# A change to a kernel

A Trainium2 kernel in raw Bass. Each change is traced through the code before it is run; then its result is given, and at the end why.

## The inputs

From the reference program:

~~~python
D_MODEL = 1024
BATCH = 1
SEQ = 1024
DEPTH = 2
DEC_BATCH = 8
DEC_SEQ = 8
PAST_LEN = 8192
PAGE_SIZE = 128
N_EVEN = (DEPTH + 1) // 2
N_ODD = DEPTH // 2
HEAD_DIM = 64
SB_HEADS = 8
SB_WIDTH = SB_HEADS * HEAD_DIM
SB_BLOCK = 128
SSM_WIDTH = D_MODEL // 2
SSM_GROUP = 16
SSM_GROUPS = SSM_WIDTH // SSM_GROUP
SSM_STATE = 64
DIL_PATTERNS = ((128, 1), (512, 4), (2048, 16))
DIL_HEADS = 4
DIL_WIDTH = DIL_HEADS * HEAD_DIM
DIL_BLOCK = 128
ML_HEADS = 4
ML_HEAD_DIM = 128
ML_WIDTH = ML_HEADS * ML_HEAD_DIM
ML_CHUNK = 64
D_FF = 4 * D_MODEL
ROPE_THETA = 10000.0
LN_EPS = 1e-5
DN_ALPHA = (2 * DEPTH) ** 0.25
DN_BETA = (8 * DEPTH) ** -0.25
EVEN_IN = 3 * SB_WIDTH + SSM_WIDTH
EVEN_OUT = SB_WIDTH + SSM_WIDTH
ODD_IN = 3 * len(DIL_PATTERNS) * DIL_WIDTH + 4 * ML_WIDTH + 2 * ML_HEADS
ODD_OUT = DIL_WIDTH + ML_WIDTH
kernel_name = "hybrid_sb_s5_dilated_mlstm_step"
~~~

The reference program's inputs, by name, type and shape:

~~~text
x_prompt: float32 [1, 1024, 1024]
x_sample: float32 [8, 8, 1024]
cache_sb_kv: float32 [1, 640, 128, 2, 8, 64]
state_ssm: float32 [1, 8, 2, 32, 64]
cache_dil0_kv: float32 [1, 8, 128, 2, 4, 64]
cache_dil1_kv: float32 [1, 8, 512, 2, 4, 64]
cache_dil2_kv: float32 [1, 8, 2048, 2, 4, 64]
state_mlstm_c: float32 [1, 8, 4, 128, 128]
state_mlstm_n: float32 [1, 8, 4, 128]
state_mlstm_m: float32 [1, 8, 4]
page_table: int32 [8, 64]
w_in_even: float32 [1, 1024, 2048]
w_out_even: float32 [1, 1024, 1024]
sb_bias: float32 [1, 8]
ssm_lambda_re: float32 [1, 32, 64]
ssm_lambda_im: float32 [1, 32, 64]
ssm_log_dt: float32 [1, 32]
ssm_b_re: float32 [1, 32, 64, 16]
ssm_b_im: float32 [1, 32, 64, 16]
ssm_c_re: float32 [1, 32, 16, 64]
ssm_c_im: float32 [1, 32, 16, 64]
ssm_d: float32 [1, 32, 16]
ssm_w_glu: float32 [1, 512, 512]
w_in_odd: float32 [1, 1024, 4360]
w_out_odd: float32 [1, 768, 1024]
mlstm_b_if: float32 [1, 2, 4]
ln_mix_g: float32 [2, 1024]
ln_mix_b: float32 [2, 1024]
ln_ffn_g: float32 [2, 1024]
ln_ffn_b: float32 [2, 1024]
ffn_w1: float32 [2, 1024, 4096]
ffn_w2: float32 [2, 4096, 1024]
~~~

## The kernel

This version passes the check below. Parts that the changes do not touch are left out, as marked.

~~~python
from contextlib import ExitStack
import numpy as np
import concourse.bass as bass
import concourse.mybir as mybir
F32 = mybir.dt.float32
I32 = mybir.dt.int32
F32R = mybir.dt.float32r
ALU = mybir.AluOpType
ACT = mybir.ActivationFunctionType
AX = mybir.AxisListType
P = 128
SEQ = 1024
DB, DS = 8, 8
NSMP = DB * DS
NT = SEQ + NSMP
D = 1024
KD = D // P
# ... lines 18 to 29 left out
def next_left(nc):
    return (nc._sbuf_addr_for_side("left") + 31) // 32 * 32
class Kernel:
    def __init__(self, nc, io, ctx):
        self.nc, self.io, self.ctx = nc, io, ctx
        self.ident = ctx.enter_context(nc.sbuf_tensor("ident", [P, P], F32))
        self.eps = ctx.enter_context(nc.sbuf_tensor("eps", [P, 1], F32))
        self.sems, self.late = [], []
        self.x = self.xT = None
        self.x_given = [io["x_prompt"][0, t * P:(t + 1) * P, :] for t in range(TT - 1)] + [io["x_sample"].rearrange("b s d -> (b s) d")]
# ... lines 40 to 44 left out
        self.xT = ctx.enter_context(self.nc.sbuf_tensor(name, [P, KD, NT], F32))
    def high_xT(self, name):
        return self.nc.alloc_sbuf_tensor_at(name, [P, KD, NT], F32R, offset=self.xT_at)
    def sem(self, name):
        self.sems.append(self.nc.alloc_semaphore(name))
        return self.sems[-1]
    def late_sem(self, name, value):
        sem = self.nc.alloc_semaphore(name)
# ... lines 53 to 58 left out
class HighWeights:
    def __init__(self, raw_at, first, second):
        self.raw_at, self.pieces = raw_at, (first, second)
    def part(self, k):
        half = self.pieces[0].shape[1]
        return self.pieces[k // half][:, k % half, :]
class Ahead:
    def __init__(self, K, name, shape, source, side="right", at=None):
        self.K, self.source, self.ctx = K, source, ExitStack()
        if at is None:
            self.w = self.ctx.enter_context(K.nc.sbuf_tensor(name, shape, F32, side=side))
        else:
            self.w = K.nc.alloc_sbuf_tensor_at(name, shape, F32, offset=at)
        self.ready = K.nc.alloc_semaphore(name + "_ld")
# ... lines 73 to 75 left out
    def close(self):
        self.ctx.close()
        self.K.sems.append(self.ready)
# ... lines 79 to 83 left out
    def __init__(self, eng, sem, base=0):
        self.eng, self.sem, self.n, self.base = eng, sem, 0, base
# ... lines 86 to 94 left out
    nc, io = K.nc, K.io
# ... lines 96 to 99 left out
        sb = lambda name, shape, dt=F32: ctx.enter_context(nc.sbuf_tensor("pe_" + name, shape, dt))
# ... lines 101 to 107 left out
        raw_at, high_at = [base, base + half, qT_at, uT_at], [base + 2 * half, base + 3 * half, qT_at + half, uT_at + half]
        raw, wL, wH = ([at(f"{n}{i}", places[i], dt) for i in range(4)] for n, places, dt in (("raw", raw_at, F32), ("wl", raw_at, F32R), ("wh", high_at, F32R)))
        kn, pad = sb("kn", [P, 2, 512]), sb("pad", [P, NTP - NT])
        banks = [ctx.enter_context(nc.psum_tensor(f"pe_b{i}", [P, 512], F32)) for i in range(NB)]
        turn_b = [ctx.enter_context(nc.psum_tensor(f"pe_t{i}", [P, 4, P], F32)) for i in range(2)]
        x_loaded, w_loaded = [K.sem(f"pe_x{i}") for i in range(RING)], [K.sem(f"pe_w{i}") for i in range(4)]
        ident_loaded, turned, x_high, x_low, padded = (K.sem("pe_" + n) for n in ("id", "trn", "xh", "xl", "pad"))
        w_high, w_low, done, v_stored, const_set = (K.sem("pe_" + n) for n in ("wh", "wl", "done", "vst", "const"))
# ... lines 116 to 121 left out
        units = [(s, "v", t, 0, HALF) for t in range(TT) for s in range(2)]
# ... lines 123 to 143 left out
        def high_tile(a, t):
            r = rows_of(t)
            for h in range(2):
                a.wait_ge(turned, 2 * t + h + 1)
                a.activation(xH[:, 4 * h:4 * h + 4, t * P:t * P + r], turn_b[h][:, :, 0:r], ACT.Copy).then_inc(x_high, 1)
        def low_tile(v, t):
            r = rows_of(t)
            for h in range(2):
                f, cols = slice(4 * h, 4 * h + 4), slice(t * P, t * P + r)
                v.wait_ge(x_high, 2 * t + h + 1)
                v.tensor_tensor(xL[:, f, cols], turn_b[h][:, :, 0:r], xH[:, f, cols].bitcast(F32), ALU.subtract).then_inc(x_low, 1)
# ... lines 155 to 298 left out
    def __init__(self, K, ctx):
        self.K = K
        sb = lambda name, shape, dt=F32: ctx.enter_context(K.nc.sbuf_tensor("si_" + name, shape, dt, side="right"))
        self.table = sb("table", [1, DB * NPAGES], I32)
        self.bias, self.mask = sb("bias", [P, 1]), sb("mask", [P, 2, 4, NSMP])
        self.hmask, self.sel = sb("hmask", [P, 2, P]), sb("sel", [P, 4, 2 * DS])
        self.table_loaded, self.loaded, self.cleared = K.sem("si_tab"), K.sem("si_ld"), K.sem("si_clr")
        self.kv_loaded = [[K.sem(f"si_kv{i}_{b}") for b in range(2)] for i in range(SLOTS)]
        self.cache = K.io["cache_sb_kv"][0].rearrange("n (p r) c h d -> n p r (c h d)", r=2)
        self.kv = []
# ... lines 309 to 316 left out
        io = self.K.io
# ... lines 318 to 351 left out
def stick_both(K, T, I, factors):
    nc, io = K.nc, K.io
    blocks = prompt_blocks()
    NB, NU, CH = len(blocks), 2 * len(blocks), PIECE * P
    with ExitStack() as ctx:
        sb = lambda name, shape, dt=F32: ctx.enter_context(nc.sbuf_tensor("ss_" + name, shape, dt))
        newacc = sb("newacc", [P, 4, P])
        places = [next_left(nc)]
# ... lines 360 to 367 left out
        kv, kv_loaded, bias, mask, hmask, sel = I.kv, I.kv_loaded, I.bias, I.mask, I.hmask, I.sel
# ... lines 369 to 385 left out
        to = ctx.enter_context(nc.psum_tensor("ss_to", [P, 512], F32))
        op = to[:, CH:CH + P]
        S = {n: K.sem("ss_" + n) for n in (
            "set", "qbd", "zn", "dve", "wn", "wnt", "wntc", "pvn", "newacc", "k_turned", "logits",
            "share", "kept", "summed", "weights", "w_turned", "wT_ready", "pv_done", "om", "sel", "out", "znc", "nkept", "nsh")}
# ... lines 391 to 570 left out
                def weigh(g):
                    v.wait_ge(S["share"], g + 1)
                    if g >= 1:
                        v.wait_ge(S["w_turned"], g)
                    v.tensor_tensor(w[:, :, :, :], z[:, :].rearrange("p (a q r) -> p r q a", a=2, r=2),
                                    left[:, g % 2, 1:2 * PAGE + 1].rearrange("p (a q r) -> p r q a", a=2, r=2), ALU.mult).then_inc(S["weights"], 1)
# ... lines 577 to 803 left out
GELU_A, GELU_B = 0.044715, 2 * (2 / np.pi) ** 0.5
LC = DS
NCH = SEQ // LC
NC = NCH + DB
QUARTER = 4
LAGS = [(0, 3), (3, 3), (6, 2)]
class SpaceInputs:
    def __init__(self, K, ctx):
        self.K = K
        sb = lambda name, shape: ctx.enter_context(K.nc.sbuf_tensor("s5i_" + name, shape, F32, side="right"))
        self.lam, self.ldt, self.ssm_d = sb("lam", [P, 2, SJ]), sb("ldt", [P, SJ]), sb("d", [P, 4])
        self.bn = sb("bn", [P, 2, SJ, SC])
        self.loaded = K.nc.alloc_semaphore("s5i_ld")
    LOADS = 7
    def load(self, sp):
        io, ld = self.K.io, self.loaded
        flat = lambda n: io[n][0].rearrange("g p -> (g p)").rearrange("(j p) -> p j", p=P)
        with self.K.nc.allow_non_contiguous_dma(reason="small"):
# ... lines 822 to 829 left out
class SpaceFactors:
    def __init__(self, K, I, ctx):
        self.K, self.I = K, I
        sb = lambda name, shape: ctx.enter_context(K.nc.sbuf_tensor("s5f_" + name, shape, F32, side="right"))
        self.cf, self.pw = sb("cf", [P, 24, SJ]), sb("pw", [P, 2, LC + 1, SJ])
        self.bb, self.tmpb = sb("bb", [P, 2, SJ, SC]), sb("tmpb", [P, SJ, SC])
        self.m8 = self.cf[:, 3, :]
        self.dt_set, self.lrdt_set, self.mag_set, self.red_set, self.trig_set, self.own = (
            K.sem("s5f_" + n) for n in ("dt", "lrdt", "mag", "red", "trig", "own"))
        self.pad_own, self.pad_zero = K.sem("s5f_pad"), K.sem("s5f_pz")
        self.c_loaded, self.h0_loaded = K.nc.alloc_semaphore("s5f_cld"), K.nc.alloc_semaphore("s5f_h0ld")
# ... lines 841 to 845 left out
        io = self.K.io
        with self.K.nc.allow_non_contiguous_dma(reason="small"):
# ... lines 848 to 889 left out
        a.activation(m8, lrdt, ACT.Exp, scale=float(LC)).then_inc(self.mag_set, 1)
# ... lines 891 to 895 left out
    def vector(self, v):
# ... lines 897 to 902 left out
        tt = lambda o, x, y, op: step(v.tensor_tensor(o, x, y, op))
# ... lines 904 to 974 left out
        while m < NCH:
            nj = min(SJ, QUARTER * NCH // m)
            for j in range(0, SJ, nj):
# ... lines 978 to 987 left out
                tt(E[:, 1, js, m:2 * m], ta, tb_, ALU.add)
                yield
            m *= 2
def state_space(K, T, I, F):
    nc, io = K.nc, K.io
    uT = T["uT"]
    K.sems.extend([I.loaded, F.c_loaded, F.h0_loaded])
    with ExitStack() as ctx:
# ... lines 996 to 1007 stand in the diff
        tiny = F.tmpb[:, :, :].rearrange("p j c -> p (j c)").rearrange("p (r j b) -> p r j b", r=2, j=SJ)
        CA = x_flat[:, 0:2 * LC * SJ * 2 * SC].rearrange("p (r t j c) -> p r t j c", r=2, t=LC, j=SJ)
        ring = K.x[:, TT - 1, :].rearrange("p (a n) -> p a n", a=2)
        h0n, cn = F.h0n, F.cn
        outs = work[0:2 * DB, 0, 0:SJ * P].rearrange("p (j s) -> p j s", j=SJ)
        X = flat2(T["kT"][:, :, :]).rearrange("p (r j k) -> p r j k", r=2, j=SJ)
        H = flat2(T["v"][:, :, :])[:, 0:2 * SJ * NC].rearrange("p (r j k) -> p r j k", r=2, j=SJ)
        W = LC * SJ * SC
# ... lines 1016 to 1020 left out
        banks = [ctx.enter_context(nc.psum_tensor(f"s5_b{i}", [P, 512], F32)) for i in range(8)]
        xb, kb, tb = banks[0:4], banks[4:6], banks[6:8]
        y_set = [banks[4:7], banks[0:3]]
        S = {n: K.sem("s5_" + n) for n in ("padz", "kz", "caz", "own",
                                           "cturn", "cS", "hturn", "h0", "wturn", "bT", "kd", "KT", "xd", "xc", "cat", "ca",
                                           "tapped", "rin", "pin", "scan", "pback", "Hset", "Hn", "yd", "yc", "lastr", "fin", "fturn", "osem", "sto")}
        pw, m8, E = F.pw, F.m8, F.E
        halves = [(SS * a, slice(SC * a, SC * a + SC)) for a in range(2)]
        with nc.Block() as block:
            @block.sync
            def _(sp):
                sp.wait_ge(S["tapped"], 1)
                sp.dma_start(wg[:, :, :], io["ssm_w_glu"][0].rearrange("(k p) n -> p k n", p=P)).then_inc(wg_loaded, 16)
                sp.wait_ge(S["osem"], 5)
# ... lines 1035 to 1049 left out
            def _(a):
# ... lines 1051 to 1055 left out
                for r in range(2):
                    a.wait_ge(S["cturn"], r + 1)
                    for lo, cols in halves:
                        src = tb[r][lo:lo + SS, :].rearrange("p (j c) -> p j c", c=2 * SC)[:, :, cols]
                        for dst in (cS[lo:lo + SS, r], cpad[lo:lo + SS, r, :, cols]):
                            a.activation(dst, src, ACT.Copy, scale=1.0 if r == 0 else -1.0).then_inc(S["cS"], 1)
# ... lines 1062 to 1064 left out
                a.activation(h0[:, 1], src[:, 1], ACT.Copy, scale=-1.0).then_inc(S["h0"], 1)
# ... lines 1066 to 1078 left out
                for q in range(4):
                    a.wait_ge(S["xd"], q + 1)
                    for jj in range(4):
# ... lines 1082 to 1090 stand in the diff
                step = Chain(v, own)
                tt = lambda o, x, y, op: step(v.tensor_tensor(o, x, y, op))
                ts = lambda o, x, s1, s2, o1, o2=None: step(v.tensor_scalar(o, x, s1, s2, o1, o2) if o2 is not None else v.tensor_scalar(o, x, s1, None, o1))
# ... lines 1094 to 1096 left out
                def output_weights():
                    ap1 = lambda r: pw[:, r, 1:LC + 1, :].unsqueeze(3).to_broadcast([P, LC, SJ, SC])
# ... lines 1099 to 1111 left out
                def forward(q):
# ... lines 1113 to 1134 left out
                def back(q):
# ... lines 1136 to 1148 left out
                def keep(q):
                    u = by_chunk(uT, q)
                    for n, (t0, nt) in enumerate(LAGS):
                        v.wait_ge(S["yd"], 3 * q + n + 1)
                        v.scalar_tensor_tensor(u[:, t0:t0 + nt, :], u[:, t0:t0 + nt, :], I.ssm_d[:, q:q + 1],
                                               y_set[q % 2][n][:, 0:nt * NC].rearrange("p (t k) -> p t k", k=NC),
                                               ALU.mult, ALU.add).then_inc(S["yc"], 1)
                def sample_finals():
                    wide8 = lambda r: pw[:, r, LC, :].unsqueeze(2).to_broadcast([P, SJ, DB])
                    xs = lambda r: X[:, r, :, NCH:NC]
# ... lines 1159 to 1161 left out
                    tt(b_, h0[:, 1], wide8(1), ALU.mult)
                    tt(a_, a_, b_, ALU.add)
                    tt(finals[:, :, :, 0], a_, xs(0), ALU.add)
                    beside(v.tensor_tensor(a_, h0[:, 0], wide8(1), ALU.mult))
                    tt(b_, h0[:, 1], wide8(0), ALU.mult)
# ... lines 1167 to 1182 stand in the diff
                for r in range(2):
                    for q in range(4):
                        mm = pe.transpose(tb[r][:, q * P:(q + 1) * P], cn[:, r, q].rearrange("p a b -> p (a b)"), K.ident[:, :])
# ... lines 1186 to 1208 left out
                tokens = lambda q: by_chunk(uT, q)
# ... lines 1210 to 1220 left out
                def taps(q):
                    if q == 1:
                        pe.wait_ge(S["xc"], 16)
                    if q >= 2:
                        pe.wait_ge(S["yc"], 3 * (q - 1))
                    pe.wait_ge(S["KT"], 8)
                    pe.wait_ge(S["cS"], 8)
                    for n, (t0, nt) in enumerate(LAGS):
                        for lag in range(t0 + nt):
                            t = max(lag, t0)
                            mm = pe.matmul(y_set[q % 2][n][:, (t - t0) * NC:nt * NC], KT[:, lag, q, :], tokens(q)[:, t - lag:t0 + nt - lag, :],
                                      start=(lag == 0), stop=False, skip_group_check=True)
                    return mm
                def outputs(q):
                    pe.wait_ge(S["Hn"], q + 1)
                    pe.wait_ge(S["ca"], 1)
                    for n, (t0, nt) in enumerate(LAGS):
                        for t in range(nt):
                            for r in range(2):
                                for jj in range(4):
                                    lo = 2 * SC * jj
                                    mm = pe.matmul(y_set[q % 2][n][lo:lo + 2 * SC, t * NC:(t + 1) * NC], CA[:, r, t0 + t, 4 * q + jj, :],
                                                   H[:, r, 4 * q + jj, :], start=False, stop=(t == nt - 1 and r == 1), skip_group_check=True)
                        mm.then_inc(S["yd"], 1)
                for q in range(4):
                    states(q)
                taps(0)
                taps(1)
# ... lines 1249 to 1280 stand in the diff
        places = lambda x, s: x[:, tokens(s)].rearrange("p (t k) -> p t k", k=NC)
        with nc.Block() as block:
            @block.sync
            def _(sp):
                sp.wait_ge(T["stored"], 48)
                ahead.start(sp)
            @block.vector
# ... lines 1288 to 1338 stand in the diff
        gb, given_gb = sb("gb", [P, 2, D]), sb("ggb", [P, 2, D]) if given else None
        stats, agg, std, rstd = sb("stats", [P, TT, 2, 6]), sb("agg", [P, TT, 2]), sb("std", [P, TT]), sb("rstd", [P, TT])
# ... lines 1341 to 1348 stand in the diff
        centred, scaled, normed, turned, high, split = (K.sem(f"{tag}_{n}") for n in ("cen", "scl", "nrm", "trn", "high", "low"))
        with nc.Block() as block:
            @block.sync
            def _(sp):
                def load(t):
                    sp.dma_start(K.x[0:rows_of(t), t, :], residual[t]).then_inc(x_loaded[t], 16)
                load(0)
                if given:
                    for n in range(2):
                        sp.dma_start(given_gb[:, n, :], given[n].partition_broadcast(P)).then_inc(given_loaded, 16)
                sp.dma_start(gb[:, 0, :], gain.partition_broadcast(P)).then_inc(gb_loaded, 16)
                sp.dma_start(gb[:, 1, :], bias.partition_broadcast(P)).then_inc(gb_loaded, 16)
# ... lines 1361 to 1367 left out
            def _(pe):
                def project(t):
                    r = rows_of(t)
                    for c in range(2):
                        u = 2 * t + c
                        if u >= 4:
# ... lines 1374 to 1386 stand in the diff
                        mm.then_inc(done, 1)
                def turn(t):
                    r = rows_of(t)
# ... lines 1390 to 1398 left out
                if high_w is None:
                    pe.wait_ge(weights.ready, 16)
                def early(u):
# ... lines 1402 to 1404 left out
                    unit_of_up(pe, out_b[(u + 2) % 4], u, ahead.high, ahead.low, high_part, low).then_inc(ahead.early, 1)
                for t in range(TT + LAG):
# ... lines 1407 to 1410 left out
                    if t == TT - 1:
                        pe.wait_ge(ahead.low_set, 1)
# ... lines 1413 to 1418 left out
            def _(v):
                step = Chain(v, steps)
                def add(t):
# ... lines 1422 to 1428 left out
                    for c in range(2):
                        cols = slice(c * 512, (c + 1) * 512)
                        v.wait_ge(done, 2 * t + c + 1)
# ... lines 1432 to 1450 left out
                def split_low(t):
                    r = rows_of(t)
                    for h in range(2):
                        v.wait_ge(high, 2 * t + h + 1)
                        f, cols = slice(4 * h, 4 * h + 4), slice(t * P, t * P + r)
                        v.tensor_tensor(low[:, f, cols], turn_b[(2 * t + h) % 4][:, :, 0:r], high_part[:, f, cols].bitcast(F32),
# ... lines 1457 to 1471 stand in the diff
                for t in range(TT + LAG):
                    if high_w and t + 2 < TT:
                        low_tile(t + 2)
# ... lines 1475 to 1490 left out
            @block.scalar
            def _(a):
                def high_tile(t):
# ... lines 1494 to 1503 stand in the diff
                    if high_w and t + 2 < TT:
                        high_tile(t + 2)
                    if t < TT:
                        r = rows_of(t)
                        a.wait_ge(agg_ready, t + 1)
                        a.activation(std[0:r, t:t + 1], agg[0:r, t, 1:2], ACT.Sqrt, bias=K.eps[0:r, :]).then_inc(std_ready, 1)
                    if t >= LAG:
                        s = t - LAG
                        r = rows_of(s)
                        for h in range(2):
                            u = 2 * s + h
                            a.wait_ge(turned, u + 1)
                            if h == 0:
                                a.wait_ge(done, 2 * s + 2)
                            a.activation(high_part[:, 4 * h:4 * h + 4, s * P:s * P + r], turn_b[u % 4][:, :, 0:r], ACT.Copy).then_inc(high, 1)
                    if t == 5:
                        ahead.set_high(a)
FC = 256
# ... lines 1522 to 1526 left out
def unit_of_up(pe, bank, u, w_high, w_low, xH, xL):
    (n0, nn), fs = THIRDS[u // KF], slice(u % KF * P, (u % KF + 1) * P)
    for k in range(KD):
        x_high, x_low = xH[:, k, n0:n0 + nn], xL[:, k, n0:n0 + nn]
# ... lines 1531 to 1533 left out
def feed_forward(K, tag, layer, xH, xL, first_w1, gain, bias, rows, behind=None):
    nc, io = K.nc, K.io
# ... lines 1536 to 1539 left out
    HSLOTS = 3
    with ExitStack() as ctx:
        sb = lambda name, shape, dt=F32: ctx.enter_context(nc.sbuf_tensor(f"{tag}_{name}", shape, dt))
        raw, loaded = first_w1.w, first_w1.ready
# ... lines 1544 to 1570 left out
        AFTER, PAIR = 3, NFC - 2
# ... lines 1572 to 1595 left out
        with nc.Block() as block:
# ... lines 1597 to 1635 left out
            def _(pe):
# ... lines 1637 to 1650 left out
                def go_down(i, c):
# ... lines 1652 to 1654 left out
                    for u in range(DOWN):
                        ts, cs = slice(u // 2 * P, (u // 2 + 1) * P), slice(u % 2 * 512, (u % 2 + 1) * 512)
# ... lines 1657 to 1664 left out
                def part_of_sum(u, s):
                    high_w, low_w = ((w2h, w2l), (last_w2h, last_w2l))[s]
                    ts, cs = slice(u // 2 * P, (u // 2 + 1) * P), slice(u % 2 * 512, (u % 2 + 1) * 512)
# ... lines 1668 to 1670 left out
                    for k in range(KF):
                        if u < DOWN - 2:
                            out, high, low = bank[:, :], hh[:, s, k, ts], hl[:, s, k, ts]
                        else:
                            out, high, low = bank[0:NSMP, :], hh[:, s, k, SEQ:NT], hh[:, s, k, NT:NTP]
# ... lines 1676 to 1928 left out
    def __init__(self, K, G, g, weights, wh, wl, xh, xl, first_xh, first_xl):
        at = lambda name, shape, offset: K.nc.alloc_sbuf_tensor_at(f"db{g}_{name}", shape, F32R, offset=offset)
        self.K, self.g, self.weights = K, g, weights
        self.wh, self.wl = at("wh", [P, KD, 2 * DW], wh), at("wl", [P, KD, 2 * DW], wl)
        self.xh, self.xl = ([at(f"{n}{i}", [P, KD, P], places[i]) for i in range(2)] for n, places in (("xh", xh), ("xl", xl)))
        self.first_xh, self.first_xl = at("xhf", [P, KD, P], first_xh), at("xlf", [P, KD, P], first_xl)
        self.x_high, self.x_split = (K.nc.alloc_semaphore(f"db{g}_{n}") for n in ("xh", "xs"))
    def count_pieces(self):
        self.w_high, self.w_split = (self.K.sem(f"db{self.g}_{n}") for n in ("wh", "ws"))
# ... lines 1938 to 1943 left out
    def high_tile(self, a, t):
        r = rows_of(t)
        a.activation(self.high(t)[:, :, 0:r], self.given(t), ACT.Copy).then_inc(self.x_high, 1)
    def low_tile(self, v, t):
        r = rows_of(t)
        v.wait_ge(self.x_high, t + 1)
        v.tensor_tensor(self.low(t)[:, :, 0:r], self.given(t), self.high(t)[:, :, 0:r].bitcast(F32), ALU.subtract).then_inc(self.x_split, 1)
    def high_piece(self, a, k):
        a.wait_ge(self.weights.ready, 16)
        a.activation(self.wh[:, k, :], self.weights.w[:, k, :], ACT.Copy).then_inc(self.w_high, 1)
    def low_piece(self, v, k):
        v.wait_ge(self.w_high, k + 1)
        v.tensor_tensor(self.wl[:, k, :], self.weights.w[:, k, :], self.wh[:, k, :].bitcast(F32), ALU.subtract).then_inc(self.w_split, 1)
    def close(self):
        self.K.sems.extend([self.x_high, self.x_split])
class FirstGroup:
    def __init__(self, K, G, weights, ahead, second):
        self.K, self.G, self.weights, self.ahead, self.second = K, G, weights, ahead, second
# ... lines 1962 to 1978 left out
        K, G, nc = self.K, self.G, self.K.nc
# ... lines 1980 to 1983 left out
        raw = G["dead_at"]
        self.w, self.wl, self.wh = self.weights.w, at("wl", [P, KD, 2 * DW], raw, F32R), at("wh", [P, KD, 2 * DW], raw + 4 * tile, F32R)
        self.xh = [at(f"xh{i}", [P, KD, P], offset, F32R) for i, offset in enumerate((raw + 8 * tile, places["w2"]))]
# ... lines 1987 to 2025 left out
        r, xh, xl = rows_of(t), self.xh[t % 2], self.xl[t % 2]
# ... lines 2027 to 2037 left out
        r, xh, xl = rows_of(t), self.xh[t % 2], self.xl[t % 2]
# ... lines 2039 to 2070 left out
    def low_tile(self, v, t):
        r = rows_of(t)
        v.wait_ge(self.x_high, t + 1)
        v.tensor_tensor(self.xl[t % 2][:, :, 0:r], self.given(t), self.xh[t % 2][:, :, 0:r].bitcast(F32), ALU.subtract).then_inc(self.x_split, 1)
# ... lines 2075 to 2112 left out
    def high_tile(self, a, t):
        r = rows_of(t)
        if t >= 2:
            a.wait_ge(self.v_done, t - 1)
        a.activation(self.xh[t % 2][:, :, 0:r], self.given(t), ACT.Copy).then_inc(self.x_high, 1)
# ... lines 2118 to 2139 left out
def dilated_both(K, G, g, weights, ahead, own, following, first):
    nc, io = K.nc, K.io
# ... lines 2142 to 2147 left out
    before = [tile_tokens(g - 1, t).start >= tile_step(g - 1) for t in range(NTL)]
    with ExitStack() as ctx:
        sb = lambda name, shape: ctx.enter_context(nc.sbuf_tensor(tag + name, shape, F32))
        ps = lambda name, shape: ctx.enter_context(nc.psum_tensor(f"{tag}ps_{name}", shape, F32))
# ... lines 2152 to 2159 left out
        wh, wl = own.wh, own.wl
# ... lines 2161 to 2177 left out
        x_split, w_split = own.x_split, own.w_split
# ... lines 2179 to 2401 left out
                def high_tile(t):
                    if t >= 2:
                        a.wait_ge(v_done, t - 1)
                    own.high_tile(a, t)
# ... lines 2406 to 2440 left out
        mm = pe.matmul(bank[:, 0:nn], w[:, k, at:at + P], xT[:, k, n0:n0 + nn], start=(k == 0), stop=(k == KD - 1))
# ... lines 2442 to 2444 left out
    nc, io = K.nc, K.io
# ... lines 2446 to 2453 left out
        sb = lambda name, shape: ctx.enter_context(nc.sbuf_tensor(tag + name, shape, F32))
# ... lines 2455 to 2460 left out
        banks = [ps(f"r{i}", [P, 512]) for i in range(4)]
# ... lines 2462 to 2470 left out
        gs, before, end_m, ends, one, m_out, wo = (row(n, [MH, NSMP]) for n in ("gs", "bf", "em", "ends", "one", "mo", "wo"))
# ... lines 2472 to 2714 left out
def dilated_combine(K, tag, oT, lse, cT, slices, beside=None):
    nc, io = K.nc, K.io
    ntok = cT.shape[2]
    with ExitStack() as ctx:
        sb = lambda name, shape: ctx.enter_context(nc.sbuf_tensor(tag + name, shape, F32))
        mx, sel, t = sb("mx", [DILH, ntok]), sb("sel", [P, 2, P]), sb("t", [P, 512])
        ex, w = [sb(f"e{g}", [DILH, ntok]) for g in range(3)], sb("w", [P, ntok])
        banks = [ctx.enter_context(nc.psum_tensor(f"{tag}b{i}", [P, 512], F32)) for i in range(6)]
        ld, dv, e_, wr, br, us, centred, summed, logs, normed = (
            K.sem(tag + n) for n in ("ld", "dv", "e", "wr", "br", "us", "cen", "sum", "log", "nrm"))
        units = [(pair, n0, nn) for n0, nn in slices for pair in range(2)]
        NS, tokens = len(slices), lambda s: slice(slices[s][0], slices[s][0] + slices[s][1])
# ... lines 2727 to 2828 left out
def mlstm_project(K, G, first_slab):
    nc, io = K.nc, K.io
# ... lines 2831 to 2834 left out
    NS = len(SLABS)
# ... lines 2836 to 2851 left out
    NB = 4
# ... lines 2853 to 3195 left out
def mlstm_states(K, G, ahead):
# ... lines 3197 to 3207 left out
    with ExitStack() as ctx:
# ... lines 3209 to 3228 left out
        bank = lambda name, shape: ctx.enter_context(nc.psum_tensor(name, shape, F32))
# ... lines 3230 to 3247 left out
        with nc.Block() as block:
# ... lines 3249 to 3258 left out
                def keep(h):
                    sp.wait_ge(co, 2 * (h + 1))
                    sp.dma_start(io["mlstm_c_sample"][0, :, h].rearrange("b v k -> v b k"), scs[:, h % 2]).then_inc(st[h % 2], 16)
# ... lines 3262 to 3447 left out
            def _(v):
# ... lines 3449 to 3478 left out
                def outputs(u):
# ... lines 3480 to 3630 left out
def program(nc, io):
    with ExitStack() as ctx:
        K = Kernel(nc, io, ctx)
        with ExitStack() as even:
            uT = even.enter_context(nc.sbuf_tensor("uT", [P, 4, NT], F32, side="right"))
            uT_at = nc._sbuf_addr_for_side("right")
# ... lines 3637 to 3641 left out
            with ExitStack() as attn:
                T = {"uT": uT}
                T["kT"] = attn.enter_context(nc.sbuf_tensor("kT", [P, 4, NT], F32, side="right"))
                T["v"] = attn.enter_context(nc.sbuf_tensor("v_sb", [P, TT, 512], F32, side="right"))
                with ExitStack() as split:
                    T["qT"] = split.enter_context(nc.sbuf_tensor("qT", [P, 4, NT], F32, side="right"))
# ... lines 3648 to 3654 left out
                K.next_stage()
                state_space(K, T, space, factors)
            sample.close()
# ... lines 3658 to 3671 stand in the diff
        G = {"dead_at": dead_at, "top_at": top, "qs_at": top - 3 * 4 * DW}
        for i, (name, shape) in enumerate((("qs", [NSMP, DW]), ("qks", [P, 4, NSMP]), ("vds", [NSMP, DW]))):
            G[name] = [nc.alloc_sbuf_tensor_at(f"{name}{g}", shape, F32, offset=top - (3 * i + g + 1) * 4 * DW) for g in range(3)]
        kept_bytes, group_bytes = 4 * (NT + TT * 4 * MH + MH * NE), 4 * KD * 2 * DW
        G["oT_at"] = dead_at + kept_bytes
# ... lines 3677 to 3755 left out
        high, low = K.high_xT("xH1"), layer.enter_context(nc.sbuf_tensor("xL1", [P, KD, NT], F32R))
        w1 = first_w1(K, 1)
        with ExitStack() as split:
            high_w = HighWeights(po1_at, *(split.enter_context(nc.sbuf_tensor(f"po1_wh{i}", [P, 3, D], F32R)) for i in range(2)))
# ... lines 3760 to 3766 left out
class FirstChunk(Ahead):
    def __init__(self, K, layer):
        super().__init__(K, f"w1_{layer}", [P, KD * FC], K.io["ffn_w1"][layer].rearrange("(k p) n -> p k n", p=P)[:, :, 0:FC], side="left")
        self.high_at = next_left(K.nc)
        self.high = self.ctx.enter_context(K.nc.sbuf_tensor(f"w1h_{layer}", [P, KD, FC], F32R, side="left"))
        self.low_at = next_left(K.nc)
        self.low = self.ctx.enter_context(K.nc.sbuf_tensor(f"w1l_{layer}", [P, KD, FC], F32R, side="left"))
        self.high_set, self.low_set, self.early = K.sem(f"w1h_{layer}"), K.sem(f"w1l_{layer}"), K.sem(f"w1e_{layer}")
        self.banks = [self.ctx.enter_context(K.nc.psum_tensor(f"up{layer}_{i}", [P, 512], F32)) for i in range(4)]
        self.next_source = K.io["ffn_w1"][layer].rearrange("(k p) n -> p k n", p=P)[:, :, FC:2 * FC]
    def second(self, sp):
# ... lines 3778 to 3870 left out
~~~

## The check

Each version is built for the chip and then run in the instruction-level simulator with its race detector on. The run must end, and the outputs must be finite and agree with the reference within bounds. A version can fail by a data race, a semaphore race, a deadlock, NaN or inf, wrong values, a read of memory that it has not written, or a refusal by the build. The simulator fills memory that was never written with NaN and refuses most reads of bytes that still belong to an earlier tile.

## Change 1, to the kernel above

~~~diff
--- before.py
+++ after.py
@@ -996,12 +996,17 @@
         sb = lambda name, shape, dt=F32: ctx.enter_context(nc.sbuf_tensor("s5_" + name, shape, dt))
         flat2 = lambda t: t.rearrange("p a b -> p (a b)")
         x_flat = flat2(K.x[:, :, :])
+        gate_at = next_left(nc)
         cS, cpad = sb("cS", [P, 2, SJ, SC]), sb("cpad", [P, 2, SJ, 2 * SC])
         bT = sb("bT", [P, 2, LC, 4, P])
         wg_at = next_left(nc)
         KT = sb("KT", [P, LC, 4, P])
         wg = T["wg"] = nc.alloc_sbuf_tensor_at("gp_wg", [P, 4, 512], F32, offset=wg_at)
         wg_loaded = T["wg_loaded"] = K.sem("gp_ld")
+        sq, y = T["sq"], T["y"] = [nc.alloc_sbuf_tensor_at("gp_" + n, [P, 4, NT], F32, offset=gate_at + 16 * NT * i) for i, n in enumerate(("sq", "y"))]
+        assert gate_at + 32 * NT <= wg_at
+        cubic, sig, gelu = (K.sem("s5_" + n) for n in ("cub", "sig", "gelu"))
+        T["gelu"] = cubic, sig, gelu
         work = sb("work", [P, 2, LC * SJ * SC])
         h0, last, finals = sb("h0", [P, 2, SJ, DB]), sb("last", [P, 2, SJ]), sb("finals", [P, SJ, DB, 2])
         outp = KT[0:SJ, LC // 2, 0:2, :]
@@ -1082,9 +1087,15 @@
                         a.activation(X[:, :, 4 * q + jj, :], xb[jj][:, 0:2 * NC].rearrange("p (r k) -> p r k", r=2), ACT.Copy).then_inc(S["xc"], 1)
                 a.wait_ge(S["fturn"], 1)
                 a.activation(outp[:, :, :], banks[7][0:SJ, 0:2 * P].rearrange("p (r s) -> p r s", r=2), ACT.Copy).then_inc(S["osem"], 1)
+                def sigmoid(q):
+                    a.wait_ge(cubic, q + 1)
+                    a.activation(sq[:, q, :], sq[:, q, :], ACT.Sigmoid, scale=float(GELU_A * GELU_B)).then_inc(sig, 1)
+                sigmoid(0)
+                sigmoid(1)
                 for q in range(4):
                     a.wait_ge(S["fturn"], 2 + q)
                     a.activation(outs[:, 4 * q:4 * q + 4, :], banks[3 if q % 2 else 7][0:2 * DB, :].rearrange("p (j s) -> p j s", j=4), ACT.Copy).then_inc(S["osem"], 1)
+                sigmoid(2)
             @block.vector
             def _(v):
                 own = S["own"]
@@ -1167,16 +1178,32 @@
                     tt(a_, a_, b_, ALU.subtract)
                     tt(finals[:, :, :, 1], a_, xs(1), ALU.add)
                     v.sem_inc(S["fin"], 1)
+                def take(q):
+                    tt(sq[:, q, :], uT[:, q, :], uT[:, q, :], ALU.mult)
+                    v.scalar_tensor_tensor(sq[:, q, :], sq[:, q, :], 1 / GELU_A, uT[:, q, :], ALU.add, ALU.mult).then_inc(cubic, 1)
+                def weigh(q):
+                    v.wait_ge(sig, q + 1)
+                    v.tensor_tensor(y[:, q, :], uT[:, q, :], sq[:, q, :], ALU.mult).then_inc(gelu, 1)
                 output_weights()
-                for q in range(4):
+                for q in range(3):
                     forward(q)
-                    if 1 <= q < 3:
-                        keep(q - 1)
                     back(q)
+                keep(0)
+                forward(3)
+                back(3)
                 v.sem_inc(S["lastr"], 1)
+                keep(1)
+                v.wait_ge(S["yc"], 6)
                 sample_finals()
+                take(0)
+                take(1)
+                weigh(0)
+                weigh(1)
                 keep(2)
+                v.wait_ge(S["yc"], 9)
+                take(2)
                 keep(3)
+                weigh(2)
             @block.tensor
             def _(pe):
                 pe.wait_ge(F.c_loaded, 64)
@@ -1249,32 +1276,48 @@
                 outputs(0)
                 taps(2)
                 outputs(1)
-                taps(3).then_inc(S["tapped"], 1)
-                outputs(2)
                 pe.wait_ge(S["lastr"], 1)
                 for r in range(2):
                     mm = pe.transpose(banks[7][0:SJ, r * P:(r + 1) * P], last[:, r, :], K.ident[:, :])
                 mm.then_inc(S["fturn"], 1)
+                taps(3).then_inc(S["tapped"], 1)
                 pe.wait_ge(S["fin"], 1)
                 for q in range(4):
-                    if q % 2 == 0:
-                        pe.wait_ge(S["osem"], 1 + q)
-                    elif q >= 3:
-                        pe.wait_ge(S["osem"], q)
+                    if q == 2:
+                        outputs(2)
+                    if q != 1:
+                        pe.wait_ge(S["osem"], max(q, 1))
                     for jj in range(4):
                         mm = pe.transpose(banks[3 if q % 2 else 7][0:2 * DB, jj * P:(jj + 1) * P],
                                           finals[:, 4 * q + jj].rearrange("p b r -> p (b r)"), K.ident[:, :])
                     mm.then_inc(S["fturn"], 1)
                 outputs(3)
-def gate_and_project(K, T, ahead):
+class EarlySplit:
+    KS = 4
+    def __init__(self, K, ahead, high_at, low_at):
+        nc = K.nc
+        self.raw = ahead
+        self.high = nc.alloc_sbuf_tensor_at("po0_whe", [P, self.KS, D], F32R, offset=high_at)
+        self.low = nc.alloc_sbuf_tensor_at("po0_wle", [P, 8, D], F32R, offset=low_at)
+        self.w_high, self.w_split = K.sem("po0_ewh"), K.sem("po0_ews")
+        self.pieces = [(k, slice(512 * c, 512 * c + 512)) for c in range(2) for k in range(self.KS)]
+    def high_piece(self, a, n):
+        k, cs = self.pieces[n]
+        a.wait_ge(self.raw.ready, 16)
+        a.activation(self.high[:, k, cs], self.raw.w[:, k, cs], ACT.Copy).then_inc(self.w_high, 1)
+    def low_piece(self, v, n):
+        k, cs = self.pieces[n]
+        v.wait_ge(self.w_high, n + 1)
+        v.tensor_tensor(self.low[:, k, cs], self.raw.w[:, k, cs], self.high[:, k, cs].bitcast(F32), ALU.subtract).then_inc(self.w_split, 1)
+def gate_and_project(K, T, ahead, early):
     nc, io = K.nc, K.io
-    GATES = [(0, 1), (1, 2), (3, 3), (6, 2)]
+    GATES = [(0, 3), (3, 3), (6, 2)]
     NG = len(GATES)
     with ExitStack() as ctx:
-        sb = lambda name, shape: ctx.enter_context(nc.sbuf_tensor("gp_" + name, shape, F32))
-        wg, sq, y = T["wg"], sb("sq", [P, 4, NT]), sb("y", [P, 4, NT])
+        wg, sq, y = T["wg"], T["sq"], T["y"]
         banks = [ctx.enter_context(nc.psum_tensor(f"gp_b{i}", [P, 512], F32)) for i in range(8)]
-        cubic, sig, gelu, done, gates, fin = (K.sem("gp_" + n) for n in ("cub", "sig", "gelu", "done", "gate", "fin"))
+        cubic, sig, gelu = T["gelu"]
+        done, gates, fin = (K.sem("gp_" + n) for n in ("done", "gate", "fin"))
         units = [(s, f) for s in range(NG) for f in range(4)]
         uT = T["uT"]
         tokens = lambda s: slice(GATES[s][0] * NC, (GATES[s][0] + GATES[s][1]) * NC)
@@ -1288,51 +1331,62 @@
             def _(v):
                 step = Chain(v, K.sem("gp_dv"))
                 def take(s):
-                    g, c = uT[:, :, tokens(s)], sq[:, :, tokens(s)]
+                    g, c = uT[:, 3, tokens(s)], sq[:, 3, tokens(s)]
                     step(v.tensor_tensor(c, g, g, ALU.mult))
                     v.scalar_tensor_tensor(c, c, 1 / GELU_A, g, ALU.add, ALU.mult).then_inc(cubic, 1)
                 def weigh(s):
-                    v.wait_ge(sig, s + 1)
-                    v.tensor_tensor(y[:, :, tokens(s)], uT[:, :, tokens(s)], sq[:, :, tokens(s)], ALU.mult).then_inc(gelu, 1)
-                def close(s):
-                    for f in range(4):
-                        v.wait_ge(gates, 4 * s + f + 1)
-                        out = K.xT[:, 4 + f, :].rearrange("p (k t) -> p t k", t=LC)[:, GATES[s][0]:GATES[s][0] + GATES[s][1], :]
-                        v.tensor_tensor(out, places(y[:, f, :], s), places(sq[:, f, :], s), ALU.mult).then_inc(fin, 1)
-                take(0)
-                take(1)
+                    v.wait_ge(sig, 3 + s + 1)
+                    v.tensor_tensor(y[:, 3, tokens(s)], uT[:, 3, tokens(s)], sq[:, 3, tokens(s)], ALU.mult).then_inc(gelu, 1)
+                def close(s, f):
+                    v.wait_ge(gates, 4 * s + f + 1)
+                    out = K.xT[:, 4 + f, :].rearrange("p (k t) -> p t k", t=LC)[:, GATES[s][0]:GATES[s][0] + GATES[s][1], :]
+                    v.tensor_tensor(out, places(y[:, f, :], s), places(sq[:, f, :], s), ALU.mult).then_inc(fin, 1)
+                for s in range(NG):
+                    take(s)
                 for s in range(NG):
                     weigh(s)
-                    if s + 2 < NG:
-                        take(s + 2)
                 for s in range(NG):
-                    close(s)
+                    for f in range(4):
+                        close(s, f)
+                        if s >= 1:
+                            early.low_piece(v, 4 * (s - 1) + f)
             @block.scalar
             def _(a):
                 for s in range(NG):
-                    a.wait_ge(cubic, s + 1)
-                    c = sq[:, :, tokens(s)]
+                    a.wait_ge(cubic, 3 + s + 1)
+                    c = sq[:, 3, tokens(s)]
                     a.activation(c, c, ACT.Sigmoid, scale=float(GELU_A * GELU_B)).then_inc(sig, 1)
                 for i, (s, f) in enumerate(units):
+                    if s >= 1:
+                        early.high_piece(a, i - 4)
                     a.wait_ge(done, i + 1)
                     if f == 0:
-                        a.wait_ge(gelu, s + 1)
+                        a.wait_ge(gelu, 3 + s + 1)
                     a.activation(sq[:, f, tokens(s)], banks[i % 8][:, 0:GATES[s][1] * NC], ACT.Sigmoid).then_inc(gates, 1)
             @block.tensor
             def _(pe):
                 pe.wait_ge(T["wg_loaded"], 16)
+                pe.wait_ge(gelu, 3)
+                def product(i, k):
+                    s, f = units[i]
+                    return pe.matmul(banks[i % 8][:, 0:GATES[s][1] * NC], wg[:, k, f * P:(f + 1) * P], y[:, k, tokens(s)],
+                                     start=(k == 0), stop=(k == 3))
+                for i in range(4):
+                    for k in range(3):
+                        product(i, k)
                 for i, (s, f) in enumerate(units):
                     if f == 0:
-                        pe.wait_ge(gelu, s + 1)
+                        pe.wait_ge(gelu, 3 + s + 1)
                     if i >= 8:
                         pe.wait_ge(gates, i - 7)
-                    for k in range(4):
-                        mm = pe.matmul(banks[i % 8][:, 0:GATES[s][1] * NC], wg[:, k, f * P:(f + 1) * P], y[:, k, tokens(s)],
-                                       start=(k == 0), stop=(k == 3))
+                    for k in range(0 if s else 3, 4):
+                        mm = product(i, k)
                     mm.then_inc(done, 1)
-def project_and_norm(K, tag, weights, kt, residual, gain, bias, high_part, low, ahead, given=None, high_w=None):
+def project_and_norm(K, tag, weights, kt, residual, gain, bias, high_part, low, ahead, given=None, high_w=None, presplit=None):
     nc, io = K.nc, K.io
     LAG = 2
+    k0 = presplit.KS if presplit else 0
+    kl = kt - k0
     with ExitStack() as ctx:
         sb = lambda name, shape: ctx.enter_context(nc.sbuf_tensor(f"{tag}_{name}", shape, F32))
         w = weights.w
@@ -1341,8 +1395,9 @@
         out_b = ahead.banks
         turn_b = [ctx.enter_context(nc.psum_tensor(f"{tag}_t{i}", [P, 4, P], F32)) for i in range(4)]
         if high_w:
-            low_w = nc.alloc_sbuf_tensor_at(tag + "_wl", [P, kt, D], F32R, offset=high_w.raw_at)
-        x_high, x_split, w_high, w_split = (K.sem(f"{tag}_{n}") for n in ("xh", "xs", "wh", "ws"))
+            low_w = presplit.low if presplit else nc.alloc_sbuf_tensor_at(tag + "_wl", [P, kt, D], F32R, offset=high_w.raw_at)
+        x_high, x_split = (K.sem(f"{tag}_{n}") for n in ("xh", "xs"))
+        w_high, w_split = (presplit.w_high, presplit.w_split) if presplit else (K.sem(f"{tag}_{n}") for n in ("wh", "ws"))
         given_loaded = K.sem(f"{tag}_gg")
         x_loaded = [K.sem(f"{tag}_x{t}") for t in range(TT)]
         gb_loaded, done, added, steps, agg_ready, std_ready = (K.sem(f"{tag}_{n}") for n in ("gb", "dn", "ad", "dve", "agg", "std"))
@@ -1374,13 +1429,17 @@
                             pe.wait_ge(added, u - 3)
                         ts, cs = slice(t * P, t * P + r), slice(c * 512, (c + 1) * 512)
                         if high_w and c == 0:
-                            pe.wait_ge(x_split, t + 1)
+                            pe.wait_ge(x_split, t + 1 if t == 0 else t + 2)
+                            if presplit and t == 0:
+                                pe.wait_ge(w_split, 2 * k0)
                         for k in range(kt):
+                            if high_w and t == 0 and c == 0 and k == kt // 2:
+                                pe.wait_ge(x_split, 2)
                             if high_w is None:
                                 mm = pe.matmul(out_b[u % 4][0:r, :], K.xT[:, k, ts], w[:, k, cs], start=(k == 0), stop=(k == kt - 1))
                                 continue
-                            if t == 0:
-                                pe.wait_ge(w_split, c * kt + k + 1)
+                            if t == 0 and k >= k0:
+                                pe.wait_ge(w_split, 2 * k0 + c * kl + k - k0 + 1)
                             parts = (low[:, k, ts], high_w.part(k)[:, cs]), (high_part[:, k, ts], high_w.part(k)[:, cs]), (low[:, k, ts], low_w[:, k, cs])
                             for n, (x, wk) in enumerate(parts):
                                 mm = pe.matmul(out_b[u % 4][0:r, :], x, wk, start=(k == 0 and n == 0), stop=(k == kt - 1 and n == 2))
@@ -1457,15 +1516,20 @@
                                         ALU.subtract).then_inc(split, 1)
                 def low_tile(t):
                     ts = slice(t * P, t * P + rows_of(t))
-                    v.wait_ge(x_high, t + 1)
+                    v.wait_ge(x_high, t + 2)
                     v.tensor_tensor(high_part[:, 0:kt, ts], K.xT[:, 0:kt, ts], low[:, 0:kt, ts].bitcast(F32), ALU.subtract).then_inc(x_split, 1)
+                def low_half(i):
+                    ks = slice(i * kt // 2, (i + 1) * kt // 2)
+                    v.wait_ge(x_high, i + 1)
+                    v.tensor_tensor(high_part[:, ks, 0:P], K.xT[:, ks, 0:P], low[:, ks, 0:P].bitcast(F32), ALU.subtract).then_inc(x_split, 1)
                 def low_weights(c):
-                    for k in range(kt):
+                    for k in range(k0, kt):
                         cs = slice(c * 512, (c + 1) * 512)
-                        v.wait_ge(w_high, c * kt + k + 1)
+                        v.wait_ge(w_high, 2 * k0 + c * kl + k - k0 + 1)
                         v.tensor_tensor(low_w[:, k, cs], w[:, k, cs], high_w.part(k)[:, cs].bitcast(F32), ALU.subtract).then_inc(w_split, 1)
                 if high_w:
-                    low_tile(0)
+                    low_half(0)
+                    low_half(1)
                     low_weights(0)
                     low_weights(1)
                     low_tile(1)
@@ -1494,10 +1558,12 @@
                     ts = slice(t * P, t * P + rows_of(t))
                     a.activation(low[:, 0:kt, ts], K.xT[:, 0:kt, ts], ACT.Copy).then_inc(x_high, 1)
                 if high_w:
-                    high_tile(0)
+                    for i in range(2):
+                        ks = slice(i * kt // 2, (i + 1) * kt // 2)
+                        a.activation(low[:, ks, 0:P], K.xT[:, ks, 0:P], ACT.Copy).then_inc(x_high, 1)
                     a.wait_ge(weights.ready, 16)
                     for c in range(2):
-                        for k in range(kt):
+                        for k in range(k0, kt):
                             a.activation(high_w.part(k)[:, c * 512:(c + 1) * 512], w[:, k, c * 512:(c + 1) * 512], ACT.Copy).then_inc(w_high, 1)
                     high_tile(1)
                 for t in range(TT + LAG):
@@ -3658,14 +3724,16 @@
             made.close()
             weights = Ahead(K, "po0_w", [P, 8, D], io["w_out_even"][0].rearrange("(k p) n -> p k n", p=P))
             po0_at = nc._sbuf_addr_for_side("right")
-            gate_and_project(K, T, weights)
+            dead_at = next_left(nc)
+            early = EarlySplit(K, weights, dead_at + 4 * KD * NT + 3 * 4 * KD * FC, po0_at)
+            gate_and_project(K, T, weights, early)
             ffn = ctx.enter_context(ExitStack())
-            dead_at = next_left(nc)
+            assert dead_at == next_left(nc)
             high, low = K.high_xT("xH0"), ffn.enter_context(nc.sbuf_tensor("xL0", [P, KD, NT], F32R))
             w1 = first_w1(K, 0)
-            with nc.sbuf_tensor("po0_wh1", [P, 4, D], F32R) as second:
-                high_w = HighWeights(po0_at, nc.alloc_sbuf_tensor_at("po0_wh0", [P, 4, D], F32R, offset=uT_at), second)
-                project_and_norm(K, "po0", weights, 8, K.x_given, io["ln_mix_g"][0], io["ln_mix_b"][0], high[:, :, :], low[:, :, :], w1, high_w=high_w)
+            with nc.sbuf_tensor("po0_wh1", [P, 4, D], F32R):
+                high_w = HighWeights(po0_at, early.high, nc.alloc_sbuf_tensor_at("po0_wh0", [P, 4, D], F32R, offset=uT_at))
+                project_and_norm(K, "po0", weights, 8, K.x_given, io["ln_mix_g"][0], io["ln_mix_b"][0], high[:, :, :], low[:, :, :], w1, high_w=high_w, presplit=early)
             weights.close()
         x_spill = [nc.dram_tensor(f"x_spill{t}", (rows_of(t), D), F32, kind="Internal").ap() for t in range(TT)]
         top = nc._sbuf_addr_for_side("right")
~~~

### Trace

1. Hunks in order.
 - `state_space` allocation: `sq`, `y` ([P,4,NT]) laid at `gate_at` over `cS`, `cpad`, `bT`; semaphores `cubic`, `sig`, `gelu` made here.
 - Scalar: `sigmoid(0..2)` around the `outs` copies.
 - Vector: `keep` moved, `take`/`weigh` for q 0..2 added.
 - Tensor: transposes of `last` moved ahead of `taps(3)`; `outputs(2)` moved between the finals' transposes (banks 7, 3).
 - `EarlySplit`: first four k of the out projection split in the gate stage.
 - `gate_and_project`: three gates; row 3 only for gelu; partial products first.
 - `project_and_norm`: `presplit`, first tile in halves.
 - `program`: addresses `dead_at`, `po0_at`, `uT_at`.

2. Space of the overlay. SJ = 2048/128 = 16 and SC = 16. `cS` is 2·16·16·4 = 2048 B, `cpad` 4096 B, `bT` 2·8·4·128·4 = 32768 B: 38912 B in all. `sq` and `y` take 16·1088 = 17408 B each, 34816 B together, so the assert holds, and neither reaches `wg` or `KT`.

3. Are `cS`, `cpad`, `bT` dead when `take(0)` writes `sq`? `v.wait_ge(S["yc"], 6)` precedes it, and `keep(1)` needed yd = 6, the end of `outputs(1)`. Matmuls complete in program order on PE, as the Trainium skill says, so the states and `taps(0)` are finished; `taps` waited for KT 8, and `outputs` for `ca`. `y` is written later still. The remaining matmuls read `KT`, uT, `CA` and `H`. Against the earlier matmuls the overlay is ordered by the yd wait; the remaining ones read none of its bytes.

4. Vector against tensor order, by hand. Vector: forward/back 0, 1, 2; `keep(0)` waits yd 3, given by `outputs(0)`, which needs Hn 1. Then forward/back 3, `lastr`, `keep(1)` at yd 6. PE: `outputs(0)`, `taps(2)` (yc 3 from `keep(0)`), `outputs(1)`, wait `lastr`, transposes, `taps(3)` (yc 6 from `keep(1)`), wait `fin`. Vector posts `fin` after `keep(1)` without needing `taps(3)`. No cycle appears here.

5. Scalar and the tail. After fturn 1 scalar writes `outp` (osem 1), then `sigmoid(0)` and `(1)` wait cubic 1, 2, which follow `sample_finals`. PE meanwhile: q=0 needs osem 1, giving fturn 2; q=1 has no wait, giving fturn 3 in bank 3; then `outputs(2)`, yd 9; q=2 needs osem 2, the bank 7 copy of q=0; q=3 needs osem 3, the bank 3 copy of q=1. Those are the exact readers of the reused banks. Vector: `weigh(0)`, `weigh(1)` on sig 1, 2; `keep(2)` on yd 9; `take(2)` gives cubic 3; `keep(3)` on yd 12 from `outputs(3)`, which waits on osem 3 only; scalar ends with `sigmoid(2)`, then `weigh(2)` on sig 3. Every waiter has its setter earlier.

6. Does the earlier `outp` write collide with `taps(3)`? `outp = KT[0:SJ, LC // 2, 0:2, :]` lies in `KT`, and fturn 1 now comes before `taps(3)` reads `KT`. `taps(3)` reads `KT[:, lag, 3, :]`; at lag 4 that is q = 3, while `outp` covers q = 0 and 1, and `taps(0)`, `taps(1)` are complete because `outputs(1)` precedes the transposes. `wg` is 4·512·4 = 8192 B, lags 0..3 exactly, ending where `outp` starts (4·4·128·4 = 8192), and its load still follows `tapped`. Disjoint bytes throughout.

7. PSUM banks. `y_set[0]` is 4..6, `y_set[1]` 0..2; transposes use 7 and 3, in neither set, so a start there clears no open group, as the zero region is one bank. `keep(1)` reads 0..2 while PE writes bank 7; `taps(3)` waits yc 6 before 0..2. The scalar copy of bank 7 is finished by osem 1 before q=0 writes it. No bank is shared by two engines at a time.

8. New vector reads. `take(q)` chains the square through `tt`, whose `step` is the same `Chain` the gate stage uses before an unchained `scalar_tensor_tensor`; the body of `Chain` is left out. uT rows 0, 1 are waited by yc 6, row 2 by yc 9. `weigh` waits sig q+1. The semaphores cubic, sig, gelu end at 3 each.

9. Gate stage counts. `take(s)` raises cubic to 4, 5, 6; scalar waits 3+s+1; `weigh` waits sig 4, 5, 6; PE waits gelu 4, 5, 6. Are the semaphores cleared between? `wg_loaded` crosses the same border, and no `next_stage` is printed between. PE: i = 0..3 do k 0..2 into banks 0..3, then k 3 with stop; i = 4..7 use banks 4..7 with k 0..3; i = 8 reuses bank 0 after gates 1. Width 3·136 = 408, under 512. Scalar overwrites `sq[:, f, tokens(s)]` after gelu 4+s, so `weigh(s)` has read row 3; rows 0..2 were read in the previous block.

10. `EarlySplit` pieces: scalar calls `i - 4` for i = 4..11, pieces 0..7; vector calls `4 * (s - 1) + f`, also 0..7, each after `w_high`. `low` is at `po0_at`, the bytes of the raw weights, and each subtraction replaces its own elements after scalar has read them.

11. Does `po0_whe` hit live bytes? It starts at dead_at + 34816 + 24576 = 59392 and spans 16384 B. If dead_at equals `gate_at`, `work` begins at 38912 + 16384 = 55296, and `outs` runs to 63488, so a store from `outs` may still read there. `high_piece` waits `raw.ready`, and the load is issued after `sp.wait_ge(T["stored"], 48)`. The binding of `stored` is left out; its name and its role before the weights load fit those stores. `sq`, `y` and `wg` (to 47104) end below. The later `po0_wh1` reserves the same range: xL0 34816, then raw, high and low of `FirstChunk` at 8192 each, so no scratch tensor lands on it.

12. `project_and_norm`. x_high and x_split: two halves, then tile t gives t+2. PE for t=0 waits 1, then 2 at k = kt//2; for t=1 waits 3. w_split: 8 early, then 8 + 4c + k − 3 for k = 4..7, matching scalar's `range(k0, kt)` per c; at c=0 PE also waits 8. `part(k)` gives k 0..3 from `early.high` and 4..7 from `uT_at`, where 17408 B hold 16384. Without `presplit` k0 = 0 and kl = kt, so the other caller keeps its counts, halves of 3 for kt = 6. In-place halves over xT are disjoint.

13. Weighing. No fault followed to an end. The riskiest access is the early high split over the `outs` bytes, closed by `raw.ready` behind `stored` at 48, whose binding is unprinted; next is `outp` inside `KT`, closed by q 0:2 against q 3. The forecast is a pass, with remaining doubt on left-out lines.

Verdict before the run: it passes the check (chance of passing: 83 in 100).

### Result

The version passed the check. It also gave the right result on a Trainium2 chip.

## Why change 1 passed

A near version read memory that it had not written, or went out of bounds:

~~~text
RuntimeError: Attempt to read data for sbuf tensor po0_wh1 (id: 94) accessed memory that's potentially conflicting with
  - po0_whe_24548 (line 1300, 
~~~

From that version to this one:

~~~diff
--- before.py
+++ after.py
@@ -1396,5 +1396,5 @@
         turn_b = [ctx.enter_context(nc.psum_tensor(f"{tag}_t{i}", [P, 4, P], F32)) for i in range(4)]
         if high_w:
-            low_w = nc.alloc_sbuf_tensor_at(tag + "_wl", [P, kt, D], F32R, offset=high_w.raw_at)
+            low_w = presplit.low if presplit else nc.alloc_sbuf_tensor_at(tag + "_wl", [P, kt, D], F32R, offset=high_w.raw_at)
         x_high, x_split = (K.sem(f"{tag}_{n}") for n in ("xh", "xs"))
         w_high, w_split = (presplit.w_high, presplit.w_split) if presplit else (K.sem(f"{tag}_{n}") for n in ("wh", "ws"))
@@ -3732,6 +3732,6 @@
             high, low = K.high_xT("xH0"), ffn.enter_context(nc.sbuf_tensor("xL0", [P, KD, NT], F32R))
             w1 = first_w1(K, 0)
-            with nc.sbuf_tensor("po0_wh1", [P, 4, D], F32R) as second:
-                high_w = HighWeights(po0_at, second, nc.alloc_sbuf_tensor_at("po0_wh0", [P, 4, D], F32R, offset=uT_at))
+            with nc.sbuf_tensor("po0_wh1", [P, 4, D], F32R):
+                high_w = HighWeights(po0_at, early.high, nc.alloc_sbuf_tensor_at("po0_wh0", [P, 4, D], F32R, offset=uT_at))
                 project_and_norm(K, "po0", weights, 8, K.x_given, io["ln_mix_g"][0], io["ln_mix_b"][0], high[:, :, :], low[:, :, :], w1, high_w=high_w, presplit=early)
             weights.close()
~~~

The easiest break was the name under which the early high weights are read. `EarlySplit` puts `po0_whe` at `dead_at + 4 * KD * NT + 3 * 4 * KD * FC`, an offset of 34816 + 24576 = 59392 B. That equals the space taken by xL0 plus the three 8192 B tensors of `FirstChunk`, so `po0_wh1` likely starts on the same bytes; the message confirms that the two names overlap.

`high_piece` writes those bytes as `po0_whe`. The near version handed `second`, which is `po0_wh1`, to `HighWeights`, so `part(k)` for k 0..3 read them under a name that had not written them. The message gives the rule that decides this: a read of `po0_wh1` is refused as "potentially conflicting with" `po0_whe`. The passing version passes `early.high` and keeps `po0_wh1` only as a reservation.

The low half has the same form: `EarlySplit.low_piece` writes `po0_wle`, while the near version's `low_w` was a fresh `po0_wl` at `high_w.raw_at`. The line `presplit.low if presplit else` keeps one name. A refusal there is likely but not run, since the first message came from the high half. In the near version the addresses likely agree, so wrong values on a chip are unlikely; not run.

The trace in hindsight. Step 5's "waits on osem 3 only" passes over the `Hn` and `ca` waits at the head of `outputs`. Step 12 decided the matter only in part: it states that `part(k)` gives k 0..3 from `early.high`, which is the protecting fact, but checks indices and bytes, not the name under which they were written. Step 11 saw that `po0_wh1` covers the same range and closed it on space alone, and step 13 ranked the `outs` overlap as riskiest. The near run shows the name was the nearer edge. Step 11's ordering by `stored` rested on a left-out binding, and step 8's chaining on the left-out body of `Chain`; the pass settles both for the simulator, and the chip run gave the right result as well.

To carry over. When a change starts filling a buffer one stage early through a second tensor laid at the same offset, check that every later read goes through the name that wrote the bytes, for both the high and the low half.
